# A change to a kernel

A Trainium2 kernel in raw Bass. Each change is traced through the code before it is run; then its result is given, and at the end why.

## The inputs

From the reference program:

~~~python
D_MODEL = 1024
BATCH = 1
SEQ = 2048
DEPTH = 1
HEAD_DIM = 64
GLA_HEADS = 4
GLA_DK = 32
GLA_DV = 64
GLA_RANK = 16
GLA_TAU = 16.0
GLA_CHUNK = 64
DSA_HEADS = 4
IDX_HEADS = 8
IDX_DIM = 64
DSA_TOPK_MAX = 256
Q_BLOCK = 128
SWA_HEADS = 8
SWA_KV_HEADS = 2
SWA_GROUP = SWA_HEADS // SWA_KV_HEADS
WINDOW = 128
D_MIX = GLA_HEADS * GLA_DV + DSA_HEADS * HEAD_DIM + SWA_HEADS * HEAD_DIM
REL_BUCKETS = 32
REL_MAX_DIST = 128
BIAS_HEADS = DSA_HEADS + SWA_HEADS
N_GROUPS = 4
EXPERTS_PER_GROUP = 8
N_EXPERTS = N_GROUPS * EXPERTS_PER_GROUP
TOP_K_IN_GROUP = 2
D_EXPERT = 512
EXPERT_BLOCK = 128
PLE_DIM = 256
EPS = 1e-6
IN_SPLITS = (
    GLA_HEADS * GLA_DK, GLA_HEADS * GLA_DK, GLA_HEADS * GLA_DV, GLA_HEADS * GLA_DV, GLA_RANK,
    DSA_HEADS * HEAD_DIM, HEAD_DIM, HEAD_DIM, IDX_HEADS * IDX_DIM, IDX_DIM, IDX_HEADS,
    SWA_HEADS * HEAD_DIM, SWA_KV_HEADS * HEAD_DIM, SWA_KV_HEADS * HEAD_DIM,
)
D_IN = sum(IN_SPLITS)
_drawn_inputs = setup_inputs
def setup_inputs(seed: int = 0) -> dict:
    key = jax.random.key(seed)
    ks = jax.random.split(key, 24)
    f32 = jnp.float32
    def nrm(k, shape, scale):
        return jax.random.normal(k, shape, f32) * scale
    return {
        'x': nrm(ks[0], (BATCH, SEQ, D_MODEL), 1.0),
        'p': nrm(ks[1], (DEPTH, BATCH, SEQ, PLE_DIM), 1.0),
        'rel_bias': nrm(ks[2], (REL_BUCKETS, BIAS_HEADS), 0.5),
        'g_mix': 1.0 + nrm(ks[3], (DEPTH, D_MODEL), 0.05),
        'w_in': nrm(ks[4], (DEPTH, D_MODEL, D_IN), D_MODEL ** -0.5),
        'gla_w_alpha': nrm(ks[5], (DEPTH, GLA_RANK, GLA_HEADS * GLA_DK), GLA_RANK ** -0.5),
        'gla_b_alpha': nrm(ks[6], (DEPTH, GLA_HEADS * GLA_DK), 0.1),
        'gla_g_norm': 1.0 + nrm(ks[7], (DEPTH, GLA_DV), 0.05),
        'swa_sinks': nrm(ks[8], (DEPTH, SWA_HEADS), 0.5),
        'w_out': nrm(ks[9], (DEPTH, D_MIX, D_MODEL), D_MIX ** -0.5),
        'g_ffn': 1.0 + nrm(ks[10], (DEPTH, D_MODEL), 0.05),
        'w_router_group': nrm(ks[11], (DEPTH, D_MODEL, N_GROUPS), D_MODEL ** -0.5),
        'b_router_group': nrm(ks[12], (DEPTH, N_GROUPS), 0.01),
        'w_router_expert': nrm(ks[13], (DEPTH, D_MODEL, N_EXPERTS), D_MODEL ** -0.5),
        'b_router_expert': nrm(ks[14], (DEPTH, N_EXPERTS), 0.01),
        'w_expert_gate': nrm(ks[15], (DEPTH, N_EXPERTS, D_MODEL, D_EXPERT), D_MODEL ** -0.5),
        'w_expert_up': nrm(ks[16], (DEPTH, N_EXPERTS, D_MODEL, D_EXPERT), D_MODEL ** -0.5),
        'w_expert_down': nrm(ks[17], (DEPTH, N_EXPERTS, D_EXPERT, D_MODEL), D_EXPERT ** -0.5),
        'w_ple': nrm(ks[18], (DEPTH, PLE_DIM, D_MODEL), PLE_DIM ** -0.5),
        'g_ple': 1.0 + nrm(ks[19], (DEPTH, D_MODEL), 0.05),
        'w_ple_gate': nrm(ks[20], (DEPTH, D_MODEL, D_MODEL), D_MODEL ** -0.5),
        'g_final': 1.0 + nrm(ks[21], (D_MODEL,), 0.05),
    }
def setup_inputs(seed=0):
    import zlib
    import numpy as np
    out = dict(_drawn_inputs(seed))
    spreads = {}
    factors = {'swa_sinks': 25.567, 'b_router_group': 4.235, 'b_router_expert': 4.846}
    for name, (base, spread) in spreads.items():
        noise = np.random.default_rng([zlib.crc32(name.encode()), seed]).standard_normal(out[name].shape)
        drawn = base * np.exp(spread * noise) if base else spread * noise
        out[name] = __import__('jax').numpy.asarray(drawn.astype(out[name].dtype))
    for name, factor in factors.items():
        out[name] = (out[name] * factor).astype(out[name].dtype)
    return out
~~~

## The kernel

This version passes the check below. Parts that the changes do not touch are left out, as marked.

~~~python
from contextlib import ExitStack
import numpy as np
import concourse.bass as bass
from concourse import mybir
F32 = mybir.dt.float32
BF16 = mybir.dt.bfloat16
F32R = mybir.dt.float32r
I32 = mybir.dt.int32
F16 = mybir.dt.float16
U8 = mybir.dt.uint8
ALU = mybir.AluOpType
ACT = mybir.ActivationFunctionType
AX = mybir.AxisListType.X
ts = bass.ts
P = 128
L = 2048
# ... lines 17 to 19 left out
CH = 512
# ... lines 21 to 29 left out
TOPK = 256
# ... lines 31 to 33 left out
NG, EPG, NE, FE = 4, 8, 32, 512
# ... lines 35 to 65 left out
SCORED = list(range(2, NT))
GROUPS = [(2, 3), (4, 5, 6, 7), (8, 9, 10, 11), (12, 13, 14, 15)]
GROUP_OF = {j: g for g, js in enumerate(GROUPS) for j in js}
LOW = 12
NRELU = 3
# ... lines 71 to 77 stand in the diff
    return P * (j + 1)
def chunks(j):
    return [(c, min(c + CH, width(j))) for c in range(0, width(j), CH)]
def scores_of(S_low, S_high, j):
    tile, first = (S_low, SCORED[0]) if j < LOW else (S_high, LOW)
    at = sum(width(i) for i in range(first, j))
    return tile[:, at:at + width(j)]
def project_and_select(nc, outer, keep, home, x, g_mix, w_in, rel_bias, proj_f, proj_t, mask_dram, bias_rows, ident, ident_ready, layer_in, w_ple, e_dram, e_squares, prefetch):
    early, body = ExitStack(), ExitStack()
    with body as ctx:
        def sb(name, shape, dt=F32, stack=ctx):
            return stack.enter_context(nc.sbuf_tensor("p1_" + name, shape, dt))
        used = []
        def sem(name):
            used.append(nc.alloc_semaphore("p1_" + name))
            return used[-1]
# ... lines 94 to 96 left out
        S_low = sb("S_low", [P, sum(width(j) for j in SCORED if j < LOW)])
# ... lines 98 to 101 left out
        S_high = sb("S_high", [P, sum(width(j) for j in range(LOW, NT))])
# ... lines 103 to 108 left out
        relu = sb("relu", [P, NRELU, 2, CH])
        above, equal = sb("above", [P, L], U8), sb("equal", [P, L], U8)
        rank = sb("rank", [P, L], F16)
        sign_of = rank[:, :].bitcast(U8).rearrange("p (c n) -> p c n", c=2)
        tri, tri_big = sb("tri", [P, P]), sb("tri_big", [P, P])
        hidden_first = sb("hidden_first", [P, 2 * P], U8)
        gain = sb("gain", [P, KD])
        ss, rs = sb("ss", [P, NT]), sb("rs", [P, NT])
# ... lines 117 to 123 stand in the diff
        rows_a, rows_s = sb("rows_a", [AH, 384]), sb("rows_s", [SH, 384])
        psX = ctx.enter_context(nc.psum_tensor("p1_psX", [P, 2, CH], F32))
        psP = ctx.enter_context(nc.psum_tensor("p1_psP", [P, 2, CH], F32))
        psI = ctx.enter_context(nc.psum_tensor("p1_psI", [P, NI, 2, CH], F32))
        lower = psX[:, 0, 0:4].bitcast(I32)
# ... lines 129 to 134 left out
        pool_set = sem("pool_set")
# ... lines 136 to 138 left out
        stored = [sem(f"stored{b}") for b in range(NSTAGE)]
        sv_stored = [sem(f"sv_stored{b}") for b in range(2)]
        w_ready = sem("w_ready")
        qI_loaded = [sem(f"qI_loaded{b}") for b in range(2)]
        rel_done, relu_done, weighed = sem("rel_done"), sem("relu_done"), sem("weighed")
# ... lines 144 to 153 stand in the diff
        e_done, e_squared, e_copied = sem("e_done"), sem("e_squared"), sem("e_copied")
        e_stored = [sem(f"e_stored{b}") for b in range(NSLOT)]
        products = []
        for c in range(NCH):
            products += [("f", m, c) for m in range(5)] + [("t", 512, 200, c * TPC + t) for t in range(TPC)]
# ... lines 159 to 162 left out
        place = {p[:3] if p[0] == "f" else (p[1], p[3]): i for i, p in enumerate(products)}
        through, n = {}, 0
        for i, p in enumerate(products):
# ... lines 166 to 174 left out
        for j in SCORED:
# ... lines 176 to 178 left out
        NREL = n
        pieces = [(j, i, ci) for j in SCORED for i in range(IP) for ci in range(len(chunks(j)))]
# ... lines 181 to 189 left out
        order = [("Q", 0), ("Q", 1), ("X", 0), ("X", 1), first(0, 0), first(1, 0), ("Q", 2), first(2, 0), first(3, 0), first(4, 0), ("X", 2)]
        order += [narrow(t) for t in range(4)] + [("Q", 3), first(0, 1), first(1, 1), ("X", 3)] + [first(m, 1) for m in (2, 3, 4)]
        done = 0
        for t in range(4, 8):
            order += [narrow(t)] + [("R", done + i) for i in range(2)]
            done += 2
        for i in range(place["f", 0, 2], len(products)):
            there = [j for j in SCORED if place[512, j // TPC * TPC + TPC - 1] + 1 <= i]
            upto = min(first_rel[there[-1], IP - 1] + len(chunks(there[-1])), done + 5)
# ... lines 199 to 206 stand in the diff
            masked, flips, counted, out = {}, {}, {}, []
            steps = [(g, b) for g in range(len(GROUPS)) for b in range(NBITS, -2, -1)]
            next_step = 0
            def on_pe(k):
                nonlocal pe_at, next_pe
                while next_pe <= k:
                    kind, i = order[next_pe]
# ... lines 214 to 218 left out
                    elif kind == "R":
                        j, _, ci = pieces[i]
                        c0, c1 = chunks(j)[ci]
                        pe_at = max(pe_at, act_done.get(("R", i - NI), 0.0)) + 0.2 + 0.9 * (c1 - c0) / CH
                    pe_done[order[next_pe]] = pe_at
                    next_pe += 1
            def on_dve():
                nonlocal dve_at, next_step
                while next_step < len(steps):
                    g, b = steps[next_step]
                    js = GROUPS[g]
# ... lines 230 to 244 stand in the diff
            ahead, k = list(helped), 0
            while k < len(order) or ahead:
                on_dve()
                ready = flips.get(ahead[0], 1e9) if ahead else 1e9
                if k < len(order) and order[k][0] in "XQ":
                    if order[k][0] == "Q":
                        act_at += 5.0
                        out.append(order[k])
                    k += 1
                    continue
                if k < len(order):
                    on_pe(k)
                    kind, i = order[k]
                    item = pe_done[order[k]]
                    if kind == "R" and i >= NRELU:
                        item = max(item, masked["piece", i - NRELU])
                else:
# ... lines 262 to 268 stand in the diff
                assert item < 1e9
                act_at = max(act_at, item)
                if kind == "M":
                    act_at += 0.65 if products[i][0] == "f" else 0.45
                    act_done["M", i] = act_at
                else:
                    j, h, ci = pieces[i]
                    c0, c1 = chunks(j)[ci]
                    act_at += 0.15 + 0.85 * (c1 - c0) / CH
                    act_done["R", i] = act_at
                    act_at += 0.1 + 1.2 * (c1 - c0) / CH
                    pool_at = max(pool_at, act_at + 0.2) + 2 * (0.25 + 1.05 * (c1 - c0) / CH)
                    masked["piece", i] = pool_at
                    if h == IP - 1 and ci == len(chunks(j)) - 1:
                        pool_at += 0.6
                        masked[j] = pool_at
                out.append(order[k])
                k += 1
            on_dve()
            assert next_step == len(steps)
            return out, pe_at, act_at, dve_at
        act_order, *ends = deal()
        assert [o for o in act_order if o[0] != "C"] == [o for o in order if o[0] != "X"]
        block = ctx.enter_context(nc.Block())
        @block.sync
        def _(sp):
# ... lines 295 to 323 left out
            for i, p in enumerate(products):
# ... lines 325 to 352 left out
                if i == len(products) - 8:
                    sp.wait_ge(rel_done, NREL)
                    sp.wait_ge(summed, NREL)
# ... lines 356 to 364 left out
        def _(pool):
            pool.memset(ident[:, :], 0.0).then_inc(ident_ready, 1)
            pool.wait_ge(ident_ready, 1)
            pool.affine_select(out=ident[:, :], in_=ident[:, :], compare_op=ALU.not_equal, fill=1.0, base=0,
                               pattern=[[-1, P]], channel_multiplier=1).then_inc(ident_ready, 1)
# ... lines 370 to 378 stand in the diff
                pool.wait_ge(rs_done, 2 * t + 1)
                pool.tensor_tensor(rs[:, t:t + 1], ss[:, t:t + 1], half[:, :], ALU.pow).then_inc(rs_done, 1)
# ... lines 381 to 394 stand in the diff
                inverse_root(t)
            def weigh_ready(c):
                pool.wait_ge(small_done, TPC * (c + 1))
                w = small[:, TPC * c:TPC * (c + 1), HD:HD + IH]
                pool.tensor_scalar(w, w, IH ** -0.5 * HD ** -0.5, None, ALU.mult).then_inc(w_ready, 1)
            def load_qI(j):
                n = j - SCORED[0]
# ... lines 402 to 408 left out
            def add(j, i, ci):
                n = first_rel[j, i] + ci
                c0, c1 = chunks(j)[ci]
                dst = scores_of(S_low, S_high, j)[:, c0:c1]
                pool.wait_ge(weighed, 2 * n + 1)
                if i == 0:
                    pool.engine_nop().then_inc(half_summed, 1)
                else:
                    pool.wait_ge(summed, n + 1 - len(chunks(j)))
                    pool.tensor_tensor(dst, dst, relu[:, n % NRELU, 0, 0:c1 - c0], ALU.add).then_inc(half_summed, 1)
                pool.wait_ge(weighed, 2 * n + 2)
                pool.wait_ge(half_summed, n + 1)
                pool.tensor_tensor(dst, dst, relu[:, n % NRELU, 1, 0:c1 - c0], ALU.add).then_inc(summed, 1)
# ... lines 422 to 434 left out
            for j in SCORED:
# ... lines 436 to 442 left out
                pool.wait_ge(summed, first_rel[j, IP - 1] + len(chunks(j)))
                diag = scores_of(S_low, S_high, j)[:, width(j) - P:width(j)]
                pool.tensor_tensor(diag, tri_big[:, :], diag, ALU.add).then_inc(S_masked, 1)
            for b in range(2):
                pool.wait_ge(qI_loaded[b], 16 * len(SCORED) // 2)
            for j in SCORED:
                pool.wait_ge(chosen, j - SCORED[0] + 1)
                pool.dma_start(mask_dram[j, :, 0:width(j)], scores_of(S_low, S_high, j).bitcast(U8)[:, 0:width(j)]).then_inc(mask_stored, 16)
            pool.wait_ge(mask_stored, 16 * NT)
        @block.scalar
        def _(act):
            def square(t):
                act.wait_ge(x_loaded[t % NX], 16 * (t // NX + 1))
                act.wait_ge(squared, t)
                act.activation(relu[:, 0, :, :].rearrange("p a d -> p (a d)"), xt[:, t % NX, :], ACT.Square, scale=D ** -0.5,
                               accum_out=ss[:, t:t + 1]).then_inc(squared, 1)
# ... lines 459 to 476 left out
            def relu_of(n):
# ... lines 478 to 480 left out
                if n >= NRELU:
                    act.wait_ge(summed, n + 1 - NRELU)
                else:
                    act.wait_ge(squared, NT)
                act.activation(relu[:, n % NRELU, :, 0:c1 - c0], psI[:, n % NI, :, 0:c1 - c0], ACT.Relu).then_inc(relu_done, 1)
            def weigh(n):
# ... lines 487 to 490 left out
                if n == first_rel[LOW, 0]:
                    act.wait_ge(mm_done, FIRST_N)
                act.wait_ge(relu_done, n + 1)
                for half in range(2):
                    src = relu[:, n % NRELU, half, 0:c1 - c0]
                    dst = scores_of(S_low, S_high, j)[:, c0:c1] if (i, half) == (0, 0) else src
                    h = HD + 2 * i + half
# ... lines 498 to 517 stand in the diff
                        square(t)
                elif kind == "M":
                    copy(i)
                elif kind == "R":
                    if act_order[at - 1][0] != "R":
                        relu_of(i)
                    if act_order[at + 1][0] == "R":
# ... lines 525 to 531 left out
            def result(i):
# ... lines 533 to 537 left out
                act.activation(dst, ps, ACT.Square, scale=D ** -0.5, accum_out=e_squares[:, t:t + 1]).then_inc(e_squared, 1)
# ... lines 539 to 550 left out
        def _(pe):
# ... lines 552 to 560 left out
            def product(i):
# ... lines 562 to 564 left out
                if p[0] == "f":
                    m, c = p[1], p[2]
                    n = sum(w for _, w in tiles[m][1])
# ... lines 568 to 592 left out
            def rel(n):
# ... lines 594 to 596 left out
                if (i, ci) == (0, 0):
                    pe.wait_ge(qI_loaded[b % 2], 16 * (b // 2 + 1))
                    pe.wait_ge(copied, place["f", 0, (width(j) - 1) // CH] + 1)
# ... lines 600 to 629 left out
            pe.wait_ge(relu_done, NREL)
# ... lines 631 to 636 left out
        def _(dve):
            steps = 0
            def chain(ins):
                nonlocal steps
                ins.then_inc(step, 1)
                steps += 1
                return steps
            def scale(t):
# ... lines 645 to 653 left out
            scale(0)
            for t in range(NT):
                if t + 1 < NT:
                    scale(t + 1)
                copy_x(t)
            def count(jj, j, value):
                W = width(j)
                return dve.tensor_scalar((above, equal)[jj % 2][:, 0:W], scores_of(S_low, S_high, j), value, None,
                                         ALU.is_ge, ALU.add, accum_out=cnt[:, jj:jj + 1])
            def search(g):
                n = len(GROUPS[g])
                for j in GROUPS[g]:
                    dve.wait_ge(S_masked, j - SCORED[0] + 1)
                for jj, j in enumerate(GROUPS[g]):
                    if jj >= 2:
                        dve.wait_ge(step, steps - 1)
                    at = chain(count(jj, j, 0.0))
                dve.wait_ge(step, at)
                at = chain(dve.tensor_scalar(lower[:, 0:n], cnt[:, 0:n], float(TOPK), -1.0, ALU.is_lt, ALU.mult))
                dve.wait_ge(step, at)
                turned_bits = g * (NBITS + 1) + 1
                dve.tensor_scalar(flip[:, 0:n], lower[:, 0:n], 1 << (NBITS - 1), None, ALU.bitwise_xor).then_inc(flipped, 1)
                dve.wait_ge(flipped, turned_bits)
                for b in range(NBITS - 1, -1, -1):
                    own = 2 if (g, b) in turns else n
                    for jj, j in enumerate(GROUPS[g][0:own]):
                        if jj >= 2:
# ... lines 681 to 689 stand in the diff
                                             op0=ALU.bitwise_xor, op1=ALU.bitwise_xor).then_inc(flipped, 1)
                    dve.wait_ge(flipped, turned_bits)
            def settle(g):
                v = flip[:, 2:4]
                side, up, low, high, carried, change = (ints[:, i, :] for i in range(6))
                for jj in (2, 3):
                    W = width(GROUPS[g][jj])
                    at = chain(dve.tensor_scalar((above, equal)[jj % 2][:, 0:W], scores_of(S_low, S_high, GROUPS[g][jj]), flip[:, jj:jj + 1].bitcast(F32), None,
                                                 ALU.is_gt, ALU.add, accum_out=cnt[:, jj:jj + 1]))
                at = chain(dve.tensor_scalar(side, v, 31, None, ALU.arith_shift_right))
                dve.wait_ge(step, at)
                at = chain(dve.tensor_tensor(up, v, side, ALU.bitwise_xor))
                dve.wait_ge(step, at)
                chain(dve.tensor_scalar(low, up, 0xFFFF, None, ALU.bitwise_and))
                at = chain(dve.tensor_scalar(high, up, 16, None, ALU.logical_shift_right))
                dve.wait_ge(step, at)
                at = chain(dve.tensor_scalar(low, low, 1.0, None, ALU.add))
                dve.wait_ge(step, at)
                at = chain(dve.scalar_tensor_tensor(out=carried, in0=low, scalar=65536.0, in1=high, op0=ALU.is_ge, op1=ALU.add))
                dve.wait_ge(step, at)
                at = chain(dve.tensor_scalar(low, low, 0xFFFF, None, ALU.bitwise_and))
                dve.wait_ge(step, at)
                at = chain(dve.tensor_scalar(high, carried, 16, None, ALU.logical_shift_left))
                dve.wait_ge(step, at)
                at = chain(dve.tensor_tensor(high, high, low, ALU.bitwise_or))
                dve.wait_ge(step, at)
                chain(dve.tensor_tensor(change, high, up, ALU.bitwise_xor))
                at = chain(dve.tensor_scalar(side, cnt[:, 2:4], float(TOPK), -1.0, ALU.is_ge, ALU.mult))
                dve.wait_ge(step, at)
                at = chain(dve.tensor_tensor(change, change, side, ALU.bitwise_and))
# ... lines 720 to 725 stand in the diff
                    s = scores_of(S_low, S_high, j)
                    v = flip[:, jj:jj + 1].bitcast(F32)
                    chain(dve.tensor_scalar(equal[:, 0:W], s, v, None, ALU.is_equal))
                    at = chain(dve.tensor_scalar(above[:, 0:W], s, v, None, ALU.is_gt, ALU.add, accum_out=need[:, 0:1]))
                    dve.wait_ge(step, at)
                    chain(dve.tensor_scalar(need[:, 1:2], need[:, 0:1], -1.0, float(TOPK), ALU.mult, ALU.add))
                    at = chain(dve.tensor_tensor_scan(rank[:, 0:W], equal[:, 0:W], equal[:, 0:W], 0.0, ALU.add, ALU.bypass))
                    dve.wait_ge(step, at)
                    at = chain(dve.scalar_tensor_tensor(out=equal[:, 0:W], in0=rank[:, 0:W], scalar=need[:, 1:2], in1=equal[:, 0:W], op0=ALU.is_le, op1=ALU.mult))
# ... lines 735 to 745 stand in the diff
def row_broadcast(ap, n):
    return bass.AP(ap.tensor, ap.offset, [[0, P], [1, n]])
def mixer_home(nc, outer, home):
    at = 0
    def view(n, *shape):
# ... lines 751 to 758 left out
    def sem(name):
        return outer.enter_context(nc.semaphore("p2_" + name))
# ... lines 761 to 765 left out
    assert at <= KD * L
# ... lines 767 to 803 left out
def mixers(nc, outer, used, kA, small, loads, mask_dram, o_dram, y_dram, ident):
    with ExitStack() as ctx:
        def sb(name, shape, dt=F32):
            return ctx.enter_context(nc.sbuf_tensor("p2_" + name, shape, dt))
        held = []
        def sem(name):
            held.append(nc.alloc_semaphore("p2_" + name))
            return held[-1]
# ... lines 812 to 855 left out
        psX = ctx.enter_context(nc.psum_tensor("p2_psX", [P, NX, CH], F32))
# ... lines 857 to 917 left out
        for p in range(NT):
# ... lines 919 to 925 left out
            order = []
# ... lines 927 to 970 left out
        def _(sp):
            def load_mask(i):
                j = ORDER[i]
                sp.dma_start(mask[:, i % 2, 0:width(j)], mask_dram[j, :, 0:width(j)]).then_inc(mask_loaded[i % 2], 16)
# ... lines 975 to 1095 left out
        def _(act):
            def scale_qA(i):
                act.wait_ge(qA_loaded[i % 2], 16 * (i // 2 + 1))
                act.activation(qA[:, i % 2, :, :], qA[:, i % 2, :, :], ACT.Copy, scale=HD ** -0.5).then_inc(qA_scaled, 1)
            def scale_qS(n):
                act.wait_ge(qS_loaded[n % 2], 32 * (n // 2 + 1))
                act.activation(qS[:, n % 2, :, :], qS[:, n % 2, :, :], ACT.Copy, scale=HD ** -0.5).then_inc(qS_scaled, 1)
            scale_qA(0)
            scale_qS(0)
            for item in items:
                kind = item[0]
                if kind == "E":
                    u, h = item[1], item[2]
                    at, i = divmod(u, AP2)
                    W = width(block_of(u))
# ... lines 1111 to 1113 left out
                    act.activation(logits[:, u % 2, h, 0:W], logits[:, u % 2, h, 0:W], ACT.Exp, bias=top[:, u % 4, 1, h:h + 1],
                                   accum_out=den[:, at % 2, 2 * i + h:2 * i + h + 1]).then_inc(exp_done, 1)
# ... lines 1116 to 1131 left out
                elif kind == "e":
                    n, k = item[1], item[2]
                    act.wait_ge(w_neg, n + 1)
                    for h in (2 * k, 2 * k + 1):
                        act.activation(lg[:, n % 2, h, :], lg[:, n % 2, h, :], ACT.Exp, bias=stats[:, n % 2, 2, h:h + 1],
                                       accum_out=stats[:, n % 2, 4, h:h + 1]).then_inc(w_exp, 1)
# ... lines 1138 to 1153 left out
                elif kind == "g":
# ... lines 1155 to 1157 left out
                    if i == 0:
                        act.wait_ge(g_loaded[b], 48 * (r // 2 + 1))
                        act.activation(gq[:, b, :], gq[:, b, :], ACT.Copy, scale=GK ** -0.5).then_inc(g_acted, 1)
                    elif i == 1:
                        act.wait_ge(g_step, 7 * r + 1)
                        act.activation(qd[:, b, :], qd[:, b, :], ACT.Exp, scale=-1.0).then_inc(g_acted, 1)
                        act.wait_ge(g_acted, done + 2)
                        act.activation(qd[:, b, :], qd[:, b, :], ACT.Ln, bias=1.0).then_inc(g_acted, 1)
# ... lines 1166 to 1328 left out
        def _(dve):
# ... lines 1330 to 1336 left out
            for item in items:
                kind = item[0]
                if kind == "Q":
                    u, ci = item[1], item[2]
                    at, i = divmod(u, AP2)
                    W = width(block_of(u))
# ... lines 1343 to 1350 left out
                    if c1 == W:
# ... lines 1352 to 1359 left out
                        dve.tensor_reduce(top[:, u % 4, 0, :], dst[:, :, 0:W], AX, ALU.max).then_inc(top_done, 1)
# ... lines 1361 to 1376 left out
                elif kind == "q":
# ... lines 1378 to 1386 left out
                    if n == 0:
                        for a in (2 * part, 2 * part + 1):
                            heads = lambda t: t.rearrange("p (g a) k -> p g a k", g=SKV)[:, :, a, first:KEYS]
                            ins = dve.tensor_tensor(heads(lg[:, 0, :, :]), psL[:, :, (a % 2) * KEYS + first:(a % 2 + 1) * KEYS], heads(nearW[:, :, :]), ALU.add)
# ... lines 1391 to 1488 left out
def mix_weights(nc, outer, ctx):
# ... lines 1490 to 1493 left out
    return w, wr, br, gain, [outer.enter_context(nc.semaphore(f"p5_w_loaded{k}")) for k in range(KD)], outer.enter_context(nc.semaphore("p5_gain_loaded")), outer.enter_context(nc.semaphore("p5_r_loaded"))
# ... lines 1495 to 1497 left out
    _, wr, br, gain, _, gain_loaded, r_loaded = weights
# ... lines 1499 to 1503 left out
def mix(nc, outer, used, o_dram, x, weights, h_dram, f_dram, ident, router, load_slice, load_rest):
    with ExitStack() as ctx:
        def sb(name, shape, dt=F32):
            return ctx.enter_context(nc.sbuf_tensor("p5_" + name, shape, dt))
        def sem(name):
            return outer.enter_context(nc.semaphore("p5_" + name))
# ... lines 1510 to 1630 left out
        def _(act):
# ... lines 1632 to 1637 left out
            def square(t):
                act.wait_ge(h_done, 2 * t + 2)
                act.wait_ge(squared, t)
                act.activation(junk[:, :], h[:, t % NB, :], ACT.Square, scale=D ** -0.5, accum_out=ss[:, t:t + 1]).then_inc(squared, 1)
# ... lines 1642 to 1699 left out
def route(nc, outer, router, slots, gates, rows, blocks, ident, prefetch, p, w_ple, room, e_dram, e_squares, f_dram, xb, x_loaded):
    with ExitStack() as ctx:
        def sb(name, shape, dt=F32):
            return ctx.enter_context(nc.sbuf_tensor("p6_" + name, shape, dt))
        def sem(name):
            return outer.enter_context(nc.semaphore("p6_" + name))
        BIG = 64.0
        LAST = NT - EARLY
        NBX = NBLK + 2
# ... lines 1709 to 1711 left out
        before = sb("before", [P, P])
# ... lines 1713 to 1729 left out
        full, order = sb("full", [P, NE]), sb("order", [P, NE])
# ... lines 1731 to 1748 left out
        step = sem("step")
# ... lines 1750 to 1765 left out
        def _(pool):
# ... lines 1767 to 1773 left out
            pool.affine_select(out=before[:, :], in_=before[:, :], compare_op=ALU.is_gt, fill=0.0, base=0, pattern=[[1, P]], channel_multiplier=-1).then_inc(made, 1)
            for par in range(2):
                pool.wait_ge(step, SLOTS_AT)
# ... lines 1777 to 1779 left out
        def _(act):
# ... lines 1781 to 1785 left out
            def result(t):
# ... lines 1787 to 1790 left out
                act.activation(emb[:, u % 4, :], psE[:, t % 2, :, :].rearrange("p a n -> p (a n)"), ACT.Square, scale=D ** -0.5,
                               accum_out=e_squares[:, t:t + 1]).then_inc(e_squared, 1)
# ... lines 1793 to 1796 left out
            act.wait_ge(step, 2)
            act.activation(vg[:, :, :], vg[:, :, :], ACT.Exp).then_inc(acted, 1)
            for t in range(OWN, LAST):
# ... lines 1800 to 1802 left out
                if t == OWN + RANKED_AT:
                    act.wait_ge(step, R_AT)
# ... lines 1805 to 1810 left out
        def _(pe):
# ... lines 1812 to 1830 left out
            for t in range(OWN, LAST):
# ... lines 1832 to 1834 left out
                if t == OWN + RANKED_AT:
                    pe.wait_ge(made, 7)
                    pe.wait_ge(step, BOTH_AT)
# ... lines 1838 to 1840 left out
                if t - OWN in PLACED_BESIDE:
                    c = PLACED_BESIDE.index(t - OWN)
                    pe.wait_ge(step, PLACED_AT[c])
# ... lines 1844 to 1847 left out
        def _(dve):
            n = 0
            def after(ins):
                nonlocal n
                ins.then_inc(step, 1)
                n += 1
                dve.wait_ge(step, n)
# ... lines 1855 to 1951 left out
def expert_weights(nc, outer, low, wd):
    gu_loaded = [[outer.enter_context(nc.semaphore(f"p7_{name}_loaded{par}")) for par in range(2)] for name in ("gate", "up")]
    return low, wd, gu_loaded, outer.enter_context(nc.semaphore("p7_d_loaded"))
def load_gate_up(sp, weights, m, e, par, w):
    low, _, gu_loaded, _ = weights
    sp.dma_start(low[:, par, m, :, :].bitcast(F32), w[0, bass.ds(e, 1), :, :].rearrange("a (k p) f -> p (a k) f", p=P)).then_inc(gu_loaded[m][par], 16)
def load_down(sp, weights, e, par, w):
    _, wd, _, d_loaded = weights
    sp.dma_start(wd[:, par, :, :], w[0, bass.ds(e, 1), :, :].rearrange("a (k p) f -> p (a k) f", p=P)).then_inc(d_loaded, 16)
def first_gathers(nc, outer, ctx, router):
    slots = router[:, :, :].rearrange("p j e -> p (j e)")[:, 0:NBLK + 2].bitcast(I32)
    xb = ctx.enter_context(nc.sbuf_tensor("p7_xb", [P, 2, D], F32))
    return slots, xb, [outer.enter_context(nc.semaphore(f"p7_x_loaded{b}")) for b in range(2)]
def experts(nc, outer, f_dram, weights, w_gate, w_up, w_down, gathers, y_dram, blocks, ident, load_next, load_tail, wg, wg_high, wg_loaded):
    with ExitStack() as ctx:
        def sb(name, shape, dt=F32):
            return ctx.enter_context(nc.sbuf_tensor("p7_" + name, shape, dt))
        def sem(name):
            return outer.enter_context(nc.semaphore("p7_" + name))
        KF = FE // P
        HK = KD // 2
        NBX = NBLK + 2
# ... lines 1974 to 1984 left out
        psX = ctx.enter_context(nc.psum_tensor("p7_psX", [P, 2, CH], F32))
# ... lines 1986 to 2004 left out
        def _(sp):
            sp.wait_ge(d_loaded, 16)
            load_down(sp, weights, 1, 1, w_down)
            for e in range(2, NE):
                used = sp.value_load(blocks[0:1, NBX + 1 + e:NBX + 2 + e], min_val=0, max_val=NBLK)
                which = sp.value_load(blocks[0:1, NBX + 3 + NE + e:NBX + 4 + NE + e], min_val=0, max_val=NE - 1)
# ... lines 2011 to 2047 left out
        def _(pool):
            def load_slots(b, par):
                pool.tensor_copy(slot[:, par:par + 1], slots[:, bass.ds(b, 1)]).then_inc(slot_set[par], 1)
            def gather(b, par, it, turns, carried):
                pool.wait_ge(slot_set[par], it)
                pool.wait_ge(turned, turns)
# ... lines 2054 to 2218 left out
def finish_weights(nc, outer, ctx):
    def sem(name):
        return outer.enter_context(nc.semaphore("p8_" + name))
    def sb(name, shape, dt=F32):
        return ctx.enter_context(nc.sbuf_tensor(name, [P, *shape], dt))
# ... lines 2224 to 2234 left out
    (wg, first_h, _, _), (w_loaded, h_loaded, _) = weights
# ... lines 2236 to 2239 left out
    wp, ptail, gp, _, _, _ = tail_places(weights)
    _, (w_loaded, h_loaded, tail_loaded) = weights
# ... lines 2242 to 2247 left out
def finish(nc, outer, h_dram, y_dram, rows, gates, e_dram, e_squares, weights, blocks, g_final, out, ident):
    with ExitStack() as ctx:
        def sb(name, shape, dt=F32):
            return ctx.enter_context(nc.sbuf_tensor("p8_" + name, shape, dt))
        def sem(name):
            return outer.enter_context(nc.semaphore("p8_" + name))
        NS = 3
        (wg, first_h, low_gu, _), (_, h_loaded0, _) = weights
# ... lines 2256 to 2382 left out
        def _(act):
# ... lines 2384 to 2388 left out
            def embedded(i):
                act.wait_ge(own_done, i + 1)
                ps = (psE[:, :, :], psG[:, 0, :, :])[i % 2].rearrange("p a n -> p (a n)")
                act.activation(e[:, i, :], ps, ACT.Square, scale=D ** -0.5, accum_out=e_squares[:, i:i + 1]).then_inc(own_squared, 1)
# ... lines 2393 to 2406 left out
            def square(t):
                act.wait_ge(gated, 2 * t + 2)
                act.wait_ge(squared, t)
                act.activation(junk, hs[:, t % NS, :], ACT.Square, scale=D ** -0.5, accum_out=ss[:, t:t + 1]).then_inc(squared, 1)
# ... lines 2411 to 2479 left out
def hybrid_block_kernel(nc, x, p, rel_bias, g_mix, w_in, gla_w_alpha, gla_b_alpha, gla_g_norm, swa_sinks, w_out, g_ffn,
# ... lines 2481 to 2483 left out
        return nc.dram_tensor(name, shape, dt, kind="Internal").ap()
# ... lines 2485 to 2493 left out
    with ExitStack() as outer:
        ident = outer.enter_context(nc.sbuf_tensor("ident", [P, P], F32))
# ... lines 2496 to 2498 left out
        e_squares = outer.enter_context(nc.sbuf_tensor("e_squares", [P, NT], F32))
        blocks = outer.enter_context(nc.sbuf_tensor("blocks", [P, NBLK + 5 + 2 * NE], I32))
        ident_ready = outer.enter_context(nc.semaphore("ident_ready"))
        with ExitStack() as keep:
            home = keep.enter_context(nc.sbuf_tensor("home", [P, KD * L], F32))
            loads = MixerLoads(*mixer_home(nc, outer, home), proj_f, proj_t, bias_rows, swa_sinks, gla_w_alpha, gla_b_alpha, gla_g_norm)
            chosen, used = project_and_select(nc, outer, keep, home, x, g_mix, w_in, rel_bias, proj_f, proj_t, mask_dram, bias_rows, ident, ident_ready, p, w_ple, e_dram, e_squares, loads.ahead)
# ... lines 2506 to 2547 left out
~~~

## The check

Each version is built for the chip and then run in the instruction-level simulator with its race detector on. The run must end, and the outputs must be finite and agree with the reference within bounds. A version can fail by a data race, a semaphore race, a deadlock, NaN or inf, wrong values, a read of memory that it has not written, or a refusal by the build. The simulator fills memory that was never written with NaN and refuses most reads of bytes that still belong to an earlier tile.

## Change 1, to the kernel above

~~~diff
--- before.py
+++ after.py
@@ -71,7 +71,7 @@
 IP = IH // 2
 NBITS = 31
 HELP_FROM = (-1, -1, 15, 30)
-SEARCH_AT, LEAN = 155.0, 0.3
+SEARCH_AT, LEAN, COUNT = 155.0, 0.3, 0.18
 W_END, G_END = 0.97, 0.95
 ORDER = [2, 6, 10, 14, 15, 13, 12, 11, 9, 8, 7, 5, 4, 3, 1, 0]
 def width(j):
@@ -117,7 +117,7 @@
         half, eps = sb("half", [P, 1]), sb("eps", [P, 1])
         flip = sb("flip", [P, 4], I32)
         cnt = sb("cnt", [P, 4])
-        signs, half_width = sb("signs", [P, 2]), sb("half_width", [P, 6])
+        signs, sums = sb("signs", [P, 2]), sb("sums", [P, 4])
         ints = sb("ints", [P, 6, 2], I32)
         need = sb("need", [P, 2])
         raw_a, raw_s = sb("raw_a", [AH, NB_BUCKETS]), sb("raw_s", [SH, NB_BUCKETS])
@@ -144,10 +144,15 @@
         half_summed, summed = sem("half_summed"), sem("summed")
         S_masked = sem("S_masked")
         chosen, mask_stored = sem("chosen"), sem("mask_stored")
+        settled, told = sem("settled"), sem("told")
         step = sem("step")
         flipped, sensed = sem("flipped"), sem("sensed")
         wp = kI[:, :].rearrange("p (k n) -> p k n", k=KP)
         pt = relu[:, 0:2, :, :].rearrange("p b a n -> p (b a n)")[:, 0:EARLY * PLE].rearrange("p (j n) -> p j n", n=PLE)
+        def side_of(j):
+            if j >= LOW:
+                return scores_of(S_low, S_high, j - 4).bitcast(F16)[:, 0:width(j)]
+            return relu[:, :, :, :].rearrange("p b a n -> p (b a n)").bitcast(F16)[:, (j - 8) * 3 * CH:(j - 8) * 3 * CH + width(j)]
         pT = relu[:, 2, 0, :].rearrange("p (b k t) -> p b k t", b=2, k=KP)
         emb = ring[:, :, :, :].rearrange("p s k n -> p s (k n)")
         p_loaded, p_turned, pT_done = sem("p_loaded"), sem("p_turned"), sem("pT_done")
@@ -199,8 +204,11 @@
             order += [("M", i)] + [("R", r) for r in range(done, upto)]
             done = upto
         assert done == NREL and [i for k, i in order if k == "M"] == list(range(len(products)))
-        helped = [(g, b) for g in range(len(GROUPS)) for b in range(HELP_FROM[g], -1, -1)]
-        turns = {which: i for i, which in enumerate(helped)}
+        SHARED = [g for g in range(len(GROUPS)) if HELP_FROM[g] >= 0]
+        helped = [(g, b) for g in SHARED for b in range(HELP_FROM[g], -2, -1)]
+        turns = {which: i for i, which in enumerate(w for w in helped if w[1] >= 0)}
+        LATE = [j for g in SHARED for j in GROUPS[g]]
+        late = {j: i for i, j in enumerate(LATE)}
         def deal():
             pe_at, pe_done, act_done = 0.0, {}, {}
             next_pe, act_at, pool_at, dve_at = 0, 25.0, 0.0, SEARCH_AT
@@ -230,15 +238,17 @@
                     if b == NBITS:
                         if any(j not in masked for j in js):
                             return
-                        dve_at = max([dve_at] + [masked[j] for j in js]) + sum(0.24 + 0.00107 * width(j) for j in js) + 0.55
+                        dve_at = max([dve_at] + [masked[j] for j in js]) + sum(COUNT + 0.00104 * width(j) for j in js) + 0.55
                     elif b >= 0:
                         shared = (g, b) in turns
                         if shared and (g, b) not in counted:
                             return
-                        dve_at += sum(0.24 + 0.00107 * width(j) for j in (js[0:2] if shared else js))
+                        dve_at += sum(COUNT + 0.00104 * width(j) for j in (js[0:2] if shared else js))
                         dve_at = max(dve_at, counted.get((g, b), 0.0)) + 0.55
+                        if b == 0 and HELP_FROM[g] >= 0:
+                            dve_at += 2.5 + 0.5 + 0.00214 * width(js[3])
                     else:
-                        dve_at += sum(0.9 + 0.00625 * width(j) for j in js) + (2.5 + 0.5 + 0.00214 * width(js[3]) if HELP_FROM[g] >= 0 else 0.0)
+                        dve_at += sum((1.4 + 0.0037 * width(j)) if HELP_FROM[g] >= 0 else (0.9 + 0.00625 * width(j)) for j in js)
                     if b >= 0:
                         flips[g, b - 1] = dve_at
                     next_step += 1
@@ -262,7 +272,8 @@
                     item = 1e9
                 if max(ready, act_at) <= item + LEAN and ready < 1e9:
                     g, b = ahead.pop(0)
-                    act_at = max(act_at, ready) + 0.5 + sum(0.35 + 0.00085 * width(j) for j in GROUPS[g][2:])
+                    assert b >= 0 or all(kind != "R" for kind, _ in order[k:])
+                    act_at = max(act_at, ready) + 0.4 + sum((0.28 + 0.0008 * width(j)) for j in GROUPS[g][2 if b >= 0 else 0:])
                     counted[g, b] = act_at + 0.1
                     out.append(("C", (g, b)))
                     continue
@@ -370,9 +381,6 @@
             pool.memset(half[:, :], -0.5).then_inc(pool_set, 1)
             pool.memset(eps[:, :], EPS).then_inc(pool_set, 1)
             pool.wait_ge(pool_set, 2)
-            for g in range(1, 4):
-                for c in range(2):
-                    pool.memset(half_width[:, 2 * g - 2 + c:2 * g - 1 + c], (width(GROUPS[g][2 + c]) + 1) / 2).then_inc(pool_set, 1)
             def inverse_root(t):
                 pool.wait_ge(squared, t + 1)
                 pool.tensor_tensor(ss[:, t:t + 1], ss[:, t:t + 1], eps[:, :], ALU.add).then_inc(rs_done, 1)
@@ -381,14 +389,14 @@
             for t in range(8):
                 inverse_root(t)
             pool.memset(tri[:, :], 0.0).then_inc(pool_set, 1)
-            pool.wait_ge(pool_set, 9)
+            pool.wait_ge(pool_set, 3)
             pool.affine_select(out=tri[:, :], in_=tri[:, :], compare_op=ALU.is_ge, fill=-1.0, base=0,
                                pattern=[[-1, P]], channel_multiplier=1).then_inc(pool_set, 1)
-            pool.wait_ge(pool_set, 10)
+            pool.wait_ge(pool_set, 4)
             pool.tensor_scalar(tri_big[:, :], tri[:, :], -NEG, None, ALU.mult).then_inc(pool_set, 1)
             pool.memset(hidden_first[:, 0:P], 0.0).then_inc(pool_set, 1)
             pool.tensor_scalar(hidden_first[:, P:2 * P], tri[:, :], -1.0, None, ALU.mult).then_inc(pool_set, 1)
-            pool.wait_ge(pool_set, 13)
+            pool.wait_ge(pool_set, 7)
             pool.dma_start(mask_dram[0, :, 0:P], hidden_first[:, P:2 * P]).then_inc(mask_stored, 16)
             pool.dma_start(mask_dram[1, :, 0:2 * P], hidden_first[:, :]).then_inc(mask_stored, 16)
             for t in range(8, NT):
@@ -498,20 +506,24 @@
                     act.activation(dst, src, ACT.Copy, scale=small[:, j, h:h + 1]).then_inc(weighed, 1)
             def sense(g, b):
                 k = turns[g, b]
-                if k == 0:
-                    act.wait_ge(pool_set, 8)
                 act.wait_ge(flipped, g * (NBITS + 1) + NBITS - b)
+                act.wait_ge(sensed, 2 * k)
                 for c in range(2):
                     j = GROUPS[g][2 + c]
-                    act.wait_ge(sensed, 4 * k)
                     act.activation(sign_of[:, c, 0:width(j)], scores_of(S_low, S_high, j), ACT.Sign, scale=-1.0, bias=flip[:, 2 + c:3 + c].bitcast(F32),
                                    accum_out=signs[:, c:c + 1]).then_inc(sensed, 1)
-                for c in range(2):
-                    act.wait_ge(sensed, 4 * k + 1 + c)
-                    act.activation(cnt[:, 2 + c:3 + c], signs[:, c:c + 1], ACT.Identity, scale=-0.5,
-                                   bias=half_width[:, 2 * g - 2 + c:2 * g - 1 + c]).then_inc(sensed, 1)
+            def tell(g):
+                at = SHARED.index(g)
+                act.wait_ge(settled, at + 1)
+                if at == 0:
+                    act.wait_ge(summed, NREL)
+                for jj, j in enumerate(GROUPS[g]):
+                    act.activation(side_of(j), scores_of(S_low, S_high, j), ACT.Sign, scale=-1.0, bias=flip[:, jj:jj + 1].bitcast(F32),
+                                   accum_out=sums[:, jj:jj + 1]).then_inc(told, 1)
             for at, (kind, i) in enumerate(act_order):
-                if kind == "C":
+                if kind == "C" and i[1] < 0:
+                    tell(i[0])
+                elif kind == "C":
                     sense(*i)
                 elif kind == "Q":
                     for t in range(i * TPC, (i + 1) * TPC):
@@ -681,9 +693,11 @@
                             dve.wait_ge(step, steps - 1)
                         at = chain(count(jj, j, flip[:, jj:jj + 1].bitcast(F32)))
                     dve.wait_ge(step, at)
-                    if own < n:
-                        dve.wait_ge(sensed, 4 * turns[g, b] + 4)
-                    at = chain(dve.tensor_scalar(lower[:, 0:n], cnt[:, 0:n], float(TOPK), float(1 << b), ALU.is_lt, ALU.mult))
+                    at = chain(dve.tensor_scalar(lower[:, 0:own], cnt[:, 0:own], float(TOPK), float(1 << b), ALU.is_lt, ALU.mult))
+                    for c in range(n - own):
+                        dve.wait_ge(sensed, 2 * turns[g, b] + c + 1)
+                        at = chain(dve.tensor_scalar(lower[:, own + c:own + c + 1], signs[:, c:c + 1], float(width(GROUPS[g][own + c]) + 1 - 2 * TOPK), float(1 << b),
+                                                     ALU.is_gt, ALU.mult))
                     dve.wait_ge(step, at)
                     turned_bits += 1
                     dve.scalar_tensor_tensor(out=flip[:, 0:n], in0=lower[:, 0:n], scalar=(1 << b) >> 1, in1=flip[:, 0:n],
@@ -720,6 +734,7 @@
                 dve.wait_ge(step, at)
                 at = chain(dve.tensor_tensor(v, v, change, ALU.bitwise_xor))
                 dve.wait_ge(step, at)
+                dve.engine_nop().then_inc(settled, 1)
             def select(g):
                 for jj, j in enumerate(GROUPS[g]):
                     W = width(j)
@@ -735,11 +750,31 @@
                     dve.wait_ge(step, at)
                     dve.scalar_tensor_tensor(out=s.bitcast(U8)[:, 0:W], in0=s, scalar=v, in1=equal[:, 0:W], op0=ALU.is_le, op1=ALU.subtract).then_inc(chosen, 1)
                     dve.wait_ge(chosen, j - SCORED[0] + 1)
+            def pick(g):
+                for jj, j in enumerate(GROUPS[g]):
+                    W = width(j)
+                    s = scores_of(S_low, S_high, j)
+                    v = flip[:, jj:jj + 1].bitcast(F32)
+                    ties = equal[:, 0:W]
+                    at = chain(dve.tensor_scalar(ties, s, v, None, ALU.is_equal))
+                    dve.wait_ge(step, at)
+                    at = chain(dve.tensor_tensor_scan(rank[:, 0:W], ties, ties, 0.0, ALU.add, ALU.bypass))
+                    dve.wait_ge(step, at)
+                    dve.wait_ge(told, late[j] + 1)
+                    at = chain(dve.tensor_scalar(need[:, 0:1], rank[:, W - 1:W], sums[:, jj:jj + 1], 0.5, ALU.add, ALU.mult))
+                    dve.wait_ge(step, at)
+                    at = chain(dve.tensor_scalar(need[:, 1:2], need[:, 0:1], float(TOPK - W // 2), None, ALU.add))
+                    dve.wait_ge(step, at)
+                    dve.scalar_tensor_tensor(out=s.bitcast(U8)[:, 0:W], in0=rank[:, 0:W], scalar=need[:, 1:2], in1=side_of(j),
+                                             op0=ALU.is_le, op1=ALU.is_le).then_inc(chosen, 1)
+                    dve.wait_ge(chosen, j - SCORED[0] + 1)
             for g in range(len(GROUPS)):
                 search(g)
                 if HELP_FROM[g] >= 0:
                     settle(g)
-                select(g)
+                    pick(g)
+                else:
+                    select(g)
     return (kA, small), used
 def toeplitz(bias_rows, h0, n):
     return bass.AP(bias_rows.tensor, bias_rows.offset + h0 * P * 384 + 127, [[383, P], [P * 384, n], [1, 256]])
~~~

### Trace

1. Hunks in order.
- Constants: `COUNT` is added for the host-side time model.
- Buffers: `half_width` [P,6] goes and `sums` [P,4] comes, a shrink of 8 bytes per partition.
- Semaphores `settled` and `told` are new. `side_of(j)` is an F16 view, over `relu` for j = 8..11 and over the scores of j-4 for j = 12..15.
- `helped` runs down to b = -1. `SHARED`, `LATE` and `late` are new.
- `deal` gets new costs and an assert.
- Pool: six memsets go, and the waits 9, 10, 13 become 3, 4, 7.
- ACT: `sense` makes two increments instead of four. `tell` is new and writes `side_of(j)` and `sums`.
- DVE: `lower` is built from `cnt` and from `signs`. `settle` ends with an `engine_nop` on `settled`. `pick` replaces `select` for groups 2 and 3.

2. Pool counts. `half` and `eps` give 2, the `tri` memset 3, the affine_select 4, then `tri_big` and two `hidden_first` writes 5, 6, 7. The waits 3, 4, 7 match. The old numbers were 6 higher, which is the six removed memsets. The old `act.wait_ge(pool_set, 8)` goes with them. Any other wait on `pool_set` would lie in left-out lines. Every printed wait is consistent.

3. `sense` and `sensed`. For turn k, ACT waits `sensed` 2k and increments to 2k+1 and 2k+2. DVE waits `2 * turns[g, b] + c + 1`, so 1 and 2 at k = 0, 31 and 32 at k = 15 (group 2, b = 0), and 33 and 34 at k = 16 (group 3, b = 30). `turns` keeps only b >= 0, so b = -1 takes no turn.
Can ACT overwrite `signs` before DVE has read it? Turn k+1 waits on `flipped`, which DVE increments after `dve.wait_ge(step, at)` covers the `lower` writes. Those orders close it.

4. Threshold. The old count was (W+1)/2 - signs/2, compared < TOPK. That is signs > W + 1 - 2·TOPK, the new immediate. For j = 10, W = 1408 gives 897. The operands are a [P,1] fp32 input in SBUF, immediates, and a 4-byte output in PSUM, which VectorE may write. `settle` counts `cnt[:, 2:4]` itself before use, so the dropped ACT writes to `cnt` are not missed.

5. Arithmetic of `pick`. With Sign(v - s), `sums` = B - A, where A is above and B below; `rank[W-1]` = E ties. A = (W - E - sums)/2, so TOPK - A = (E + sums)/2 + TOPK - W/2, the two tensor_scalars. The result is (rank <= need) <= side. Side -1 gives 0; side 1 gives 1; side 0 gives 1 only when the rank is past `need`. This agrees with the mask of `select`. The values are right if `side_of` still holds ACT's bytes.

6. `deal` and its assert. `assert b >= 0 or all(kind != "R" ...)` needs group 2's search to finish after the last R. Pieces number 4·(2·1 + 4·2 + 4·3 + 4·4) = 152; 64 of them belong to group 3, at about 2.6 of Pool time each, near 165. Group 2's search costs about 16·6.9 plus 16·3.9, near 170, and starts late: group 1 needs about 32·4.7 plus a select of 24 after its masks, while group 2's 48 pieces take about 115. The finish falls roughly 60 after the last R. A rough sum only, but the assert probably holds.
`flips[g, -1]` is set at b = 0, so `(g, -1)` becomes ready. After it, `(3, 30)` becomes ready when `flips[3, 30]` is set at b = 31. No stall in the model.

7. Waits of `tell`. For g = 2, `at` = 0: `settled` >= 1 and `summed` >= NREL. DVE increments `settled` once after each `settle`. `told` goes 1..4 for j = 8..11 and 5..8 for j = 12..15; `late[j] + 1` matches. `flip` is not rewritten until search(3), after all four `told` waits of pick(2). `sign_of` shares bytes with `rank`, but group 3's `sense` waits on a `flipped` that follows pick(2). No cycle and no semaphore race here.

8. Bounds of `side_of`. `relu` has 3·2·512 fp32 = 6144 F16 per partition; j = 11 takes 4608 to 6144. For j = 12, the slot of 8 has 1152 fp32 = 2304 F16 and 1664 are used; for j = 15, the slot of 11 has 3072 and 2048 are used. All in bounds.

9. Who else touches the scores of 8..11 when `tell(3)` writes them? `pick(2)` puts the mask of j = 8 in bytes 0..1151 of that slot and increments `chosen`. Pool then issues `pool.dma_start(mask_dram[j, :, 0:width(j)], scores_of(S_low, S_high, j).bitcast(U8)[:, 0:width(j)]).then_inc(mask_stored, 16)`. That DMA reads bytes 0..1151. `tell(3)` for j = 12 writes bytes 0..3327 of the same slot.
Does anything make the write follow the read? `tell(3)` waits `settled` >= 2. That comes from DVE after search(3) and settle(3), whose printed waits are `S_masked`, `step`, `flipped` and `sensed`. DVE's `chosen` wait shows its own write is complete, not the DMA. Pool's `S_masked` increments all precede its store loop, so they carry nothing about the stores. The only printed wait on `mask_stored` is `pool.wait_ge(mask_stored, 16 * NT)` at Pool's end. The Trainium skill's DMA page gives the completion semaphore as the sign that a DMA is done, and ACT never gets it. The long search makes an actual overlap unlikely, but the two accesses are unordered, which a race detector reports. The same holds for slots 9, 10, 11.

10. Who else touches `relu` around `tell(2)`? `pt` is `relu[:, 0:2, ...]` and `pT` is `relu[:, 2, 0, :]`, for the early embedding products. Near the last products the sync queue does `sp.wait_ge(rel_done, NREL)` and `sp.wait_ge(summed, NREL)`, the release condition for reusing those bytes. The load itself is in left-out lines. `tell(2)` uses the same condition, `act.wait_ge(summed, NREL)`, and writes fp32 positions 0..575 for j = 8, inside `pt`. Neither side's printed waits name the other: `tell` has no `p_loaded` or `p_turned`, and it runs inside ACT's loop, with `result` defined after it. This is a second likely unordered overlap, though its deciding lines are unseen.

11. Other new reads: `rank[:, W - 1:W]` is read after the `step` wait on its scan. `need[:, 1:2]` is waited for. The mask output lies in slot j and `side_of(j)` elsewhere. These close.

12. Weighing. The fault resting wholly on printed lines is step 9: ACT's Sign output over the scores of 8..11 against Pool's mask-store DMAs reading them, with no wait on `mask_stored` leading to ACT. Step 10 points the same way and would come earlier in the run. If step 10's overlap really lands, values could also be wrong, but the detector should speak first. A build stop through the assert of step 6 is the lesser risk. The forecast is a data race.

Verdict before the run: it fails with a data race (chance of passing: 7 in 100).

### Result

The version failed with a data race.

~~~text
RaceCondition: Single-core race (core 0)
WRITE(p1_S_low) without proper synchronization with prior op READ(p1_S_low) that updates p1_mask_stored to 144, but this WRITE only waited on p1_mask_stored >= 32. The prior op is SDMA packets on SWDGE queue 0 (qPoolDynamic) engines 0,1,2,3,4,5,6,7,8,9,10,11,12,13,14,15 (#22 on engine 0).
Prior Instruction I-1483 :  PL DMACopy wait:S[p1_chosen]>=7 out=[dt.uint8@mask_dram_set+2097152:[[2048, 128], [1, 1152]]] in=[dt.uint8@p1_S_low_set+16896:[[38400, 128], [1, 1152]]] queue=qPoolDynamic mode=Copy oob_is_err=True cce_op=AluOpType.bypass single_packet=False ant_dge_precooked=False  update:S[p1_mask_stored]+=16
Current Instruction I-2946 : ACT Activation wait:S[p1_settled]>=2 out=[dt.float16@p1_S_low_set+8448:[[19200, 128], [1, 1664]], dt.float32@p1_sums_set:[[4, 128], [1, 1]]] in=[dt.float32@p1_S_high_set:[[7424, 128], [1, 1664]], dt.float32@p1_flip_set:[[4, 128], [1, 1]], -1, 0] func=ActivationFunctionType.Sign  update:S[p1_told]++1
~~~

## Trying a fix

Step 9 found it: I-2946 is `tell(3)` writing j = 12's side bytes, I-1483 the mask store of j = 8, whose read ends at 144. ACT is ordered only after `p1_mask_stored >= 32`; stores through j = 11 need 16 * LOW = 192.

~~~diff
--- before.py
+++ after.py
@@ -518,4 +518,6 @@
                 if at == 0:
                     act.wait_ge(summed, NREL)
+                else:
+                    act.wait_ge(mask_stored, 16 * LOW)
                 for jj, j in enumerate(GROUPS[g]):
                     act.activation(side_of(j), scores_of(S_low, S_high, j), ACT.Sign, scale=-1.0, bias=flip[:, jj:jj + 1].bitcast(F32),
~~~

The twelve stores of j = 0 to 11 make exactly 192, so every read of the four reused slots is complete. The store of j = 12 follows `chosen`, which follows `told` and thus this wait, so no uncounted increment races. The first twelve stores need only `pick(2)`, so no cycle appears. The remaining risk is an overlap on `relu` with the early embedding loads in left-out lines, though the run had already got past `tell(2)`. Chance of passing: 77 in 100.

The patched version passed the check.

The run confirms that the added wait removes the reported race in the simulator; the patched version was not run on a chip. It cures the fault. It gives up some overlap: `tell(3)` for j = 12 also waits for the stores of 9 to 11, which an intermediate count could not separate safely. "need only `pick(2)`" is false: the printed store loop also follows Pool's `summed`, `qI_loaded` and masking work. The `relu` risk was a guess at left-out lines; the check reported nothing there.

## Why change 1 failed

The rule is on the Trainium skill's DMA page: the ordering a kernel author has for a DMA is its completion semaphore. `act.wait_ge(settled, at + 1)` proves that DVE finished, not that Pool's DMA has read its source. A chip has no other order here, so a late store would send sign bytes as the mask. The long search makes that unlikely; not run. Before the change, no printed ACT line wrote an earlier block's slot after its mask was made.

The trace in hindsight. The forecast before the first run was right. Step 9 decided it.

Step 10 is false in "a second likely unordered overlap": the patched version keeps `tell(2)` and its `relu` writes unchanged and raised no race there. It rested on left-out lines, which presumably hold the ordering. Step 12's "would come earlier in the run" fell with it, since the report names `tell(3)`. Step 9's "ACT never gets it" is right for the stores of blocks 8 to 11, but not for every store: the report shows that ACT is ordered after the first two stores, through lines that are not printed.

Step 6 was a rough estimate. The program built and ran, so the assert held. The patched version also settles the arithmetic of steps 4 and 5 and the new waits of steps 3 and 7 for the simulator.

To carry over. When a change reuses a buffer as scratch, list the DMAs that still read it and look for a wait on their completion semaphore that comes before the new write, on the writer's own engine or on another engine that the writer in turn waits for. A wait on the engine that produced the stored data does not cover the DMA's read.
